# A change to a kernel

A Trainium2 kernel in raw Bass. Each change is traced through the code before it is run; then its result is given, and at the end why.

## The inputs

From the reference program:

~~~python
D_MODEL = 1024
BATCH = 1
SEQ = 256
DEPTH = 2
ML_HEADS = 4
ML_DIM = 128
ML_WIDTH = ML_HEADS * ML_DIM
ML_CHUNK = 64
CONV_W = 4
AT_HEADS = 8
AT_KV_HEADS = 2
AT_DIM = 64
AT_WIDTH = AT_HEADS * AT_DIM
KV_WIDTH = AT_KV_HEADS * AT_DIM
IDX_HEADS = 4
IDX_DIM = 64
TOPK_MAX = 256
Q_BLOCK = 128
ROPE_THETA = 500000.0
D_FF_DENSE = 2816
N_EXPERTS = 8
TOP_K_EXPERTS = 2
D_FF_EXPERT = 3584
ALPHA = (2 * DEPTH) ** 0.25
BETA = (8 * DEPTH) ** -0.25
LN_EPS = 1e-5
N_DENSE = (DEPTH + 1) // 2
N_MOE = DEPTH // 2
PROJ_SIZES = (ML_WIDTH, ML_WIDTH, ML_WIDTH, ML_WIDTH, ML_HEADS, ML_HEADS,
              AT_WIDTH, KV_WIDTH, KV_WIDTH, IDX_HEADS * IDX_DIM, IDX_DIM, IDX_HEADS)
D_IN_PROJ = sum(PROJ_SIZES)
kernel_name = "hybrid_mlstm_dsa_moe_deepnorm"
_drawn_inputs = setup_inputs
def setup_inputs(seed: int = 0) -> dict:
    key = jax.random.key(seed)
    ks = jax.random.split(key, 24)
    def nrm(k, shape, scale):
        return jax.random.normal(k, shape, jnp.float32) * scale
    return {
        "x": nrm(ks[0], (BATCH, SEQ, D_MODEL), 1.0),
        "w_in": nrm(ks[1], (DEPTH, D_MODEL, D_IN_PROJ), D_MODEL ** -0.5),
        "ml_conv_w": nrm(ks[2], (DEPTH, CONV_W, 2 * ML_WIDTH), CONV_W ** -0.5),
        "ml_conv_b": nrm(ks[3], (DEPTH, 2 * ML_WIDTH), 0.02),
        "ml_i_b": nrm(ks[4], (DEPTH, ML_HEADS), 0.1),
        "ml_f_b": 3.0 + jnp.linspace(0.0, 3.0, ML_HEADS, dtype=jnp.float32)[None, :] + nrm(ks[5], (DEPTH, ML_HEADS), 0.1),
        "ml_norm_g": 1.0 + nrm(ks[6], (DEPTH, ML_WIDTH), 0.02),
        "idx_k_norm_g": 1.0 + nrm(ks[7], (DEPTH, IDX_DIM), 0.02),
        "idx_k_norm_b": nrm(ks[8], (DEPTH, IDX_DIM), 0.02),
        "w_out": nrm(ks[9], (DEPTH, D_MODEL, D_MODEL), BETA * D_MODEL ** -0.5),
        "ln1_g": 1.0 + nrm(ks[10], (DEPTH, D_MODEL), 0.02),
        "ln1_b": nrm(ks[11], (DEPTH, D_MODEL), 0.02),
        "ln2_g": 1.0 + nrm(ks[12], (DEPTH, D_MODEL), 0.02),
        "ln2_b": nrm(ks[13], (DEPTH, D_MODEL), 0.02),
        "ffn_w_gate": nrm(ks[14], (N_DENSE, D_MODEL, D_FF_DENSE), D_MODEL ** -0.5),
        "ffn_w_up": nrm(ks[15], (N_DENSE, D_MODEL, D_FF_DENSE), D_MODEL ** -0.5),
        "ffn_w_down": nrm(ks[16], (N_DENSE, D_FF_DENSE, D_MODEL), BETA * D_FF_DENSE ** -0.5),
        "moe_w_router": nrm(ks[17], (N_MOE, D_MODEL, N_EXPERTS), D_MODEL ** -0.5),
        "moe_b_router": nrm(ks[18], (N_MOE, N_EXPERTS), 0.01),
        "moe_w_gate": nrm(ks[19], (N_MOE, N_EXPERTS, D_MODEL, D_FF_EXPERT), D_MODEL ** -0.5),
        "moe_w_up": nrm(ks[20], (N_MOE, N_EXPERTS, D_MODEL, D_FF_EXPERT), D_MODEL ** -0.5),
        "moe_w_down": nrm(ks[21], (N_MOE, N_EXPERTS, D_FF_EXPERT, D_MODEL), BETA * D_FF_EXPERT ** -0.5),
    }
def setup_inputs(seed=0):
    import zlib
    import numpy as np
    out = dict(_drawn_inputs(seed))
    spreads = {}
    factors = {'ml_conv_b': 7.637,
     'ml_i_b': 49.613,
     'ml_norm_g': 6.923,
     'idx_k_norm_g': 28.959,
     'idx_k_norm_b': 51.626,
     'moe_b_router': 13.079}
    for name, (base, spread) in spreads.items():
        noise = np.random.default_rng([zlib.crc32(name.encode()), seed]).standard_normal(out[name].shape)
        drawn = base * np.exp(spread * noise) if base else spread * noise
        out[name] = jnp.asarray(drawn.astype(out[name].dtype))
    for name, factor in factors.items():
        out[name] = (out[name] * factor).astype(out[name].dtype)
    return out
~~~

## The kernel

This version passes the check below. Parts that the changes do not touch are left out, as marked.

~~~python
from contextlib import ExitStack
import numpy as np
import concourse.bass as bass
from concourse import mybir
F32 = mybir.dt.float32
F32R = mybir.dt.float32r
I32 = mybir.dt.int32
U32 = mybir.dt.uint32
ALU = mybir.AluOpType
ACT = mybir.ActivationFunctionType
AX = mybir.AxisListType
P = 128
SEQ, D = 256, 1024
T = SEQ // P
KT = D // P
DEPTH = 2
ML_H, ML_D = 4, 128
ML_W = ML_H * ML_D
CONV = 4
AT_H, AT_KV, AT_D = 8, 2, 64
IDX_H = 4
# ... lines 22 to 27 left out
C_MQ, C_MK, C_MV, C_MO = 0, ML_W, 2 * ML_W, 3 * ML_W
C_GATE = 4 * ML_W
C_END = C_GATE + 2 * ML_H + AT_H * AT_D + 2 * AT_KV * AT_D + (IDX_H + 1) * AT_D + IDX_H
# ... lines 31 to 40 left out
CH = 512
# ... lines 42 to 69 left out
def build_program(nc, x, w_in, w_out, ffn_gate, ffn_up, ffn_down, w_router, b_router, moe_gate, moe_up, moe_down,
                  feat_params, row_params, ln_params, consts, out):
    with ExitStack() as ctx:
        def sb(name, shape, dt=F32):
# ... lines 74 to 76 left out
        def layer_sem(name):
            return [sem(f"{name}_{l}") for l in range(DEPTH)]
        x_tok = sb("x_tok", [P, T, D])
        xT = sb("xT", [P, KT, SEQ])
# ... lines 81 to 86 left out
        xs = sb("xs", [P, 2, KT, SEQ], F32R)
# ... lines 88 to 156 left out
        bank = [ctx.enter_context(nc.psum_tensor(f"bank{i}", [P, CH], F32)) for i in range(2)]
        hid_ps = ctx.enter_context(nc.psum_tensor("bank23", [P, T, CH], F32))
        bank += [hid_ps[:, t, :] for t in range(T)]
        bank += [ctx.enter_context(nc.psum_tensor(f"bank{i}", [P, CH], F32)) for i in range(4, 8)]
# ... lines 161 to 165 left out
        ones = cst[:, K_ONES:K_ONES + SEQ]
# ... lines 167 to 171 left out
        tile0_mm = sem("tile0_mm")
        xs_hi, xs_lo = sem("xs_hi"), sem("xs_lo")
        slot_full = [sem(f"slot_full{i}") for i in range(NSLOT)]
# ... lines 175 to 183 stand in the diff
        itr_mm, itr_ev = layer_sem("itr_mm"), layer_sem("itr_ev")
        idx_mm, idx_ev, idx_used = layer_sem("idx_mm"), layer_sem("idx_ev"), layer_sem("idx_used")
        atr_mm, atr_ev = layer_sem("atr_mm"), layer_sem("atr_ev")
        gate_row, gtr_mm, gtr_ev = layer_sem("gate_row"), layer_sem("gtr_mm"), layer_sem("gtr_ev")
        vo_mm, v_ev, o_ev, og_ok = layer_sem("vo_mm"), layer_sem("v_ev"), layer_sem("o_ev"), layer_sem("og_ok")
        mrow_mm, mls_mm, ml_e, ml_d, ml_p, num_mm, mix_ml = (
            layer_sem(n) for n in ("mrow_mm", "mls_mm", "ml_e", "ml_d", "ml_p", "num_mm", "mix_ml"))
        sc_mm, sc_max, sc_exp, ptr_mm, pt_ok, pv_mm, mix_at = (
            layer_sem(n) for n in ("sc_mm", "sc_max", "sc_exp", "ptr_mm", "pt_ok", "pv_mm", "mix_at"))
        mtr_mm, op_mm = layer_sem("mtr_mm"), layer_sem("op_mm")
        half_read = layer_sem("half_read")
        hi_ok, lo_ok, w_read = sem("hi_ok"), sem("lo_ok"), sem("w_read")
# ... lines 196 to 204 left out
        sel_ok, ga_mm, ga_hi, ga_lo, st_mm, st_ev, eo_lo, eo_hi, back_mm, y_add = (
            sem(n) for n in ("sel_ok", "ga_mm", "ga_hi", "ga_lo", "st_mm", "st_ev", "eo_lo", "eo_hi", "back_mm", "y_add"))
        def by_k(m, r0, c0, c1, k):
# ... lines 208 to 230 stand in the diff
                n_split += 1
                add(by_k(w_out[l], i * 2 * P, 0, D, 2), (lo_ok, n_split))
            if l == 0:
                FIRST_DENSE, SPLIT_DENSE = len(stream), n_split
                downs = []
                for c, w in DENSE:
                    for m in (ffn_gate[0], ffn_up[0]):
                        parts = [(0, 4), (CH, 4)] if w == CH else [(0, KT)]
                        for r0, k in parts:
                            n_split += 1
                            add(by_k(m, r0, c, c + w, k), (lo_ok, n_split))
                    for d in downs:
                        n_split += 1
                        add(d, (lo_ok, n_split))
                    v = ffn_down[0, c:c + w, :].rearrange("(p j) n -> p j n", p=P)
                    downs = [(v[:, j:j + 2, :], 2, D) for j in range(0, w // P, 2)]
                for d in downs:
                    n_split += 1
                    add(d, (lo_ok, n_split))
                N_DENSE = n_split - SPLIT_DENSE
        N_STREAM, N_SPLIT = len(stream), n_split
        def slot_view(s, k, n):
            return ring[:, s, 0:k * n].rearrange("p (k n) -> p k n", k=k)
        def chunk_view(n):
# ... lines 255 to 260 stand in the diff
        for j in range(TURN):
            for c in range(UNITS + 1):
                for part in ("gate", "up") if c < UNITS else ():
                    ORDER += [(j, c, part, 0), (j, c, part, 1)]
# ... lines 265 to 271 left out
        wd_v = moe_down.rearrange("a e (c p j) n -> p (a e) c j n", p=P, j=CH // P)
        class Run:
            def __init__(self, first, split0, shapes, it=0):
                self.first, self.split0, self.shapes, self.it = first, split0, shapes, it
            def raw(self, i):
                return ring[:, (self.first + i) % NSLOT, :]
            def parts(self, i):
                k, n = self.shapes[i % len(self.shapes)]
                return [split[:, (self.split0 + i) % NSPLIT, h, 0:k * n].rearrange("p (k n) -> p k n", k=k)
                        for h in range(2)]
            def wait_full(self, eng, i):
                n = self.first + i
# ... lines 284 to 292 stand in the diff
            return Run(N_STREAM, N_SPLIT, [(2, D) if o[2] == "down" else (4, CH) for o in ORDER], it)
        def dense_stops():
            i, stops = 0, []
            for c in range(len(DENSE) + 1):
                for part in ("gate", "up") if c < len(DENSE) else ():
                    n = 2 if DENSE[c][1] == CH else 1
                    stops.append((part, c, list(range(i, i + n))))
                    i += n
                if c:
                    n = 2 if DENSE[c - 1][1] == CH else 1
                    stops.append(("down", c - 1, list(range(i, i + n))))
                    i += n
            return stops
        def turn_stops(j):
            i, stops = j * PER_TURN // TURN, []
            for c in range(UNITS + 1):
                for part in ("gate", "up") if c < UNITS else ():
                    stops.append((part, c, [i, i + 1]))
                    i += 2
                if c:
                    stops.append(("down", c - 1, [i, i + 1]))
# ... lines 314 to 319 left out
        def _(sp):
            for t in range(T):
                sp.dma_start(x_tok[:, t], x[0, t * P:(t + 1) * P, :]).then_inc(in_x[t], 16)
            for n, (src, _, _, _) in enumerate(stream):
                if n >= NSLOT:
                    sp.wait_ge(*stream[n - NSLOT][3])
                sp.dma_start(chunk_view(n), src).then_inc(slot_full[n % NSLOT], 16)
            def turn(it, pair):
                for i, (j, c, part, half) in enumerate(ORDER):
                    e = bass.ds(pair * TURN + j, 1)
                    n = N_STREAM + i
                    if isinstance(it, int) and i < NSLOT:
                        sp.wait_ge(*stream[n - NSLOT][3])
                    else:
                        sp.wait_ge(lo_ok, it * PER_TURN + (N_SPLIT + i - NSLOT + 1))
                    if part == "down":
                        src, k, w = wd_v[:, e, c, 2 * half:2 * half + 2], 2, D
                    else:
                        m = wg_v if part == "gate" else wu_v
                        src, k, w = m[:, e, 4 * half:4 * half + 4, c * CH:(c + 1) * CH], 4, CH
# ... lines 340 to 354 left out
        def _(pool):
            pool.dma_start(ident, consts[:, K_ID:K_ID + P]).then_inc(in_ident, 16)
            pool.wait_ge(xt_ready, 2)
# ... lines 358 to 382 left out
        def _(pe):
            mm = nc.tensor.matmul
            tr = nc.tensor.transpose
            def x_transposes(stage):
                for t in range(T):
                    if stage:
                        pe.wait_ge(x_ready, (stage - 1) * T + t + 1)
# ... lines 390 to 392 left out
                    for h in range(2):
# ... lines 394 to 396 left out
                        i.then_inc(xt_mm, 1)
            def token_halves(l, n, banks, done, halves=(0, 1)):
                for half in halves:
                    wait_chunk(pe, n + half)
                    w = chunk_view(n + half)
                    for t in range(T):
                        for j in range(4):
                            i = mm(banks[t][:, :], xT[:, 4 * half + j, t * P:(t + 1) * P], w[:, j, :],
                                   start=half == 0 and j == 0, stop=half == 1 and j == 3)
                        if half:
# ... lines 407 to 424 stand in the diff
                    ah, al = a(kk)
                    mm(o, ah, hi[:, kk, cols], start=first and kk == 0, stop=False)
# ... lines 427 to 451 stand in the diff
                    for t in range(T):
                        i = tr(bank[0][:, f * SEQ + t * P:f * SEQ + (t + 1) * P],
                               att[:, t, A_IQ + f * P:A_IQ + (f + 1) * P], ident)
                i.then_inc(itr_mm[l], 1)
                pe.wait_ge(dup_ok[l], T)
# ... lines 457 to 463 stand in the diff
                    for t in range(T):
                        o = (0, P)[t]
                        i = mm(bank[h][:, o:o + (t + 1) * P], iqT[a:a + AT_D, h // 2, t * P:(t + 1) * P],
# ... lines 467 to 470 left out
                pe.wait_ge(qk_ev[l], 4)
                for f in range(4):
                    for t in range(T):
                        i = tr(bank[4 + f // 2][:, (f % 2) * SEQ + t * P:(f % 2) * SEQ + (t + 1) * P],
# ... lines 475 to 477 left out
                for g in range(AT_KV):
                    for t in range(T):
                        i = tr(bank[6][:, g * SEQ + t * P:g * SEQ + (t + 1) * P],
# ... lines 481 to 489 left out
                token_halves(l, c0 + 9, bank[0:2], vo_mm[l])
# ... lines 491 to 505 left out
                for h in range(ML_H):
# ... lines 507 to 515 left out
                    mm(d[1], mld[:, h, 2 * P:3 * P], one, start=False, stop=True).then_inc(num_mm[l], 1)
# ... lines 517 to 538 left out
                def values(h):
# ... lines 540 to 543 left out
                    o = slice(h * AT_D, (h + 1) * AT_D)
                    pT = probsT[:, h % 3]
                    mm(bank[4][:, o], pT[:, 0:P], att[:, 0, v:v + AT_D], start=True, stop=True)
                    mm(bank[5][:, o], pT[:, P:2 * P], att[:, 0, v:v + AT_D], start=True, stop=False)
                    mm(bank[5][:, o], pT[:, 2 * P:3 * P], att[:, 1, v:v + AT_D], start=False, stop=True
# ... lines 549 to 555 left out
                for h in range(AT_H + 4):
                    if h == 2:
                        token_halves(l, c0 + 11, bank[2:4], vo_mm[l], halves=(1,))
                    if h < AT_H:
                        scores(h)
                    if 2 <= h < AT_H + 2:
                        prob_transposes(h - 2)
                    if h >= 4:
                        values(h - 4)
# ... lines 565 to 577 stand in the diff
                        i = product(bank[g][:, :], run, q,
                                    lambda kk: [xs[:, m, 2 * q + kk, t * P:(t + 1) * P] for m in range(2)], 2,
                                    slice(c * CH, (c + 1) * CH), q == 0, q == 3)
                        if q == 3 and g < 3:
                            i.then_inc(op_mm[l], 1)
                    i.then_inc(w_read, 1)
# ... lines 584 to 588 left out
            def units(run, stops, base, n_units, tiles, x_of, width, first_gate=None, last_up=None):
                def transposes(u):
                    pe.wait_ge(h_ok, base + (u + 1))
# ... lines 592 to 597 left out
                for part, u, chunks in stops:
                    w = width(u)
                    if part == "down" and u == n_units - 1:
                        transposes(u)
                    if part == "gate":
                        pe.wait_ge(g_silu, base + u)
                    elif part == "up":
                        if u:
                            pe.wait_ge(ht_lo, base + u)
                        else:
                            pe.wait_ge(h_ok, base + u)
                    else:
                        pe.wait_ge(ht_lo, base + (u + 1))
                    for n, i in enumerate(chunks):
                        pe.wait_ge(lo_ok, run.count(i + 1))
                        k = run.shapes[i][0]
                        for t in range(tiles):
                            if part == "down":
                                for half in range(2):
                                    r = product(bank[4 + 2 * t + half][:, :], run, i,
                                                lambda kk: [hs[:, t, m, 2 * n + kk, :] for m in range(2)], k,
                                                slice(half * CH, (half + 1) * CH), u == 0 and n == 0,
# ... lines 620 to 622 left out
                            else:
                                r = product(bank[(0 if part == "gate" else 2) + t][:, 0:w], run, i,
                                            lambda kk: x_of(t, 4 * n + kk), k, slice(0, w), n == 0,
                                            n == len(chunks) - 1)
                        r.then_inc(w_read, 1)
                        if part == "gate" and n == 0 and u:
                            transposes(u - 1)
                    if part == "gate" and u == 0 and first_gate:
                        first_gate()
# ... lines 632 to 638 stand in the diff
            def router():
                pe.wait_ge(xt_ready, 12)
                pe.wait_ge(in_rows, 48)
                for t in range(T):
                    for k in range(KT):
                        i = mm(bank[0][:, t * NEXP:(t + 1) * NEXP], xT[:, k, t * P:(t + 1) * P], wr[:, k, :],
                               start=k == 0, stop=k == KT - 1)
                i.then_inc(rt_mm, 1)
                pe.wait_ge(rt_mask, 1)
                mm(bank[1][:, 0:8], triu, routed[:, 0, :], start=True, stop=True).then_inc(ga_mm, GA0)
                mm(bank[1][:, 8:16], ones[:, 0:P], routed[:, 0, :], start=True, stop=False)
                mm(bank[1][:, 8:16], triu, routed[:, 1, :], start=False, stop=True).then_inc(st_mm, ST0)
                mm(bank[1][:, 16:24], ones[:, 0:P], routed[:, 0, :], start=True, stop=False)
                mm(bank[1][:, 16:24], ones[:, 0:P], routed[:, 1, :], start=False, stop=True).then_inc(rk_mm, 1)
            def gather(E):
                pe.wait_ge(sel_ok, E * 2 + 1)
                for h in range(2):
                    for kk in range(4):
                        k = 4 * h + kk
                        for t in range(T):
                            i = mm(bank[6 + h][:, kk * P:(kk + 1) * P], x_tok[:, t, k * P:(k + 1) * P],
                                   sel[:, t, :], start=t == 0, stop=t == T - 1)
                    i.then_inc(ga_mm, 1)
            def experts(it, final=False):
                for j in range(TURN):
# ... lines 664 to 678 left out
                    for half in range(2):
                        pe.wait_ge((eo_lo, eo_hi)[half], E + 1)
                        for t in range(T):
                            mm(bank[BACK[2 * half + t]][:, :], selT[:, t, :], eo[:, half * CH:(half + 1) * CH],
# ... lines 683 to 700 left out
                experts(2 * TURNS - 1, final=True)
        @block.scalar
        def _(act):
# ... lines 704 to 719 stand in the diff
                act.wait_ge(ln_v[l], step + 1)
                fn(r, r, ACT.Exp, scale=-0.5).then_inc(rs_ok[l], 1)
            def norm_rsqrt(l, which):
                for t in range(T):
                    rsqrt_start(l, 2 + T * which + t, mv[:, t, 1:2], rs[:, t:t + 1])
            def split_hi(run, i):
                run.wait_full(act, i)
                if run.split0 + i >= NSPLIT:
                    act.wait_ge(w_read, run.count(i - NSPLIT + 1))
                k, n = run.shapes[i % len(run.shapes)]
# ... lines 730 to 745 stand in the diff
                           bias=feat[0:ML_H, l, PC_I:PC_I + 1]).then_inc(gate_ev[l], 1)
                        fn(gate[0:ML_H, 1, :], bank[4][0:ML_H, SEQ:2 * SEQ], ACT.Identity,
                           bias=feat[0:ML_H, l, PC_F:PC_F + 1]).then_inc(gate_ev[l], 1)
                        act.wait_ge(gate_ev[l], 2)
                        fn(gate[0:ML_H, 2, :], gate[0:ML_H, 1, :], ACT.Abs).then_inc(gate_ev[l], 1)
                        act.wait_ge(gate_ev[l], 3)
                        fn(gate[0:ML_H, 2, :], gate[0:ML_H, 2, :], ACT.Exp, scale=-1.0).then_inc(gate_ev[l], 1)
                        act.wait_ge(gate_ev[l], 4)
# ... lines 754 to 759 stand in the diff
                act.wait_ge(itr_mm[l], 2)
                copy(ikT, bank[1][:, 0:SEQ]).then_inc(itr_ev[l], 1)
                q_or_k(l, 2)
# ... lines 763 to 768 left out
                for b in range(3):
                    act.wait_ge(atr_mm[l], b + 1)
                    dst = aqT[:, 2 * b:2 * b + 2] if b < 2 else akT
                    copy(dst, bank[4 + b][:, :].rearrange("p (f s) -> p f s", f=2)).then_inc(atr_ev[l], 1)
                act.wait_ge(gtr_mm[l], 1)
                copy(gT, bank[7][:, 0:T * ML_H].rearrange("p (t h) -> p t h", t=T)).then_inc(gtr_ev[l], 1)
# ... lines 775 to 780 left out
                for t in range(T):
                    act.wait_ge(vo_mm[l], t + 1)
                    copy(v_tok[:, t], bank[t][:, :]).then_inc(v_ev[l], 1)
# ... lines 784 to 786 left out
                split_hi(out_run(l), 0)
                def mix_hi(g):
                    t, half, b = MIX_TR[g]
                    act.wait_ge(mtr_mm[l], g + 1)
                    copy(xs[:, 0, 4 * half:4 * half + 4, t * P:(t + 1) * P],
                         bank[b][:, :].rearrange("p (k n) -> p k n", k=4)).then_inc(xs_hi, 1)
# ... lines 793 to 810 left out
                split_hi(out_run(l), 3)
                for i in range(2):
                    split_hi(turn_run(0) if l else dense_run(), i)
                norm_rsqrt(l, 0)
                x_evacuate(2 * l + 1)
            def units(run, stops, base, n_units, tiles, width, last, first_gate=None, last_up=None):
                def hidden(u):
                    act.wait_ge(ht_mm, base + (u + 1))
                    w = width(u) // P
                    copy(hs[:, 0:tiles, 0, 0:w, :], hidden_banks(tiles, w)).then_inc(ht_hi, 1)
                for part, u, chunks in stops:
                    if part == "down" and u == n_units - 1:
                        hidden(u)
                    for n, i in enumerate(chunks):
                        if i + 2 < last:
                            split_hi(run, i + 2)
                        if part == "gate" and n == 0 and u:
                            hidden(u - 1)
                    if part == "gate":
                        act.wait_ge(w_read, run.count(chunks[-1] + 1))
# ... lines 831 to 834 left out
                    if part == "gate" and u == 0 and first_gate:
                        first_gate()
                    if part == "up" and u == n_units - 1 and last_up:
                        last_up()
# ... lines 839 to 844 stand in the diff
                for h in range(2):
                    act.wait_ge(ga_mm, E * 2 + (GA0 + h + 1))
                    copy(xs[:, 0, 4 * h:4 * h + 4, 0:P], bank[6 + h][:, :].rearrange("p (k n) -> p k n", k=4)
                         ).then_inc(ga_hi, 1)
            def experts(it, final=False):
                run = turn_run(it)
                for j in range(TURN):
                    E = it * TURN + j
                    more_to_come = not (final and j == TURN - 1)
                    def choice_transposed():
                        act.wait_ge(st_mm, E + (ST0 + 1))
                        copy(selT, bank[1][:, 0:SEQ].rearrange("p (t n) -> p t n", t=T)).then_inc(st_ev, 1)
                    units(run, turn_stops(j), it * (TURN * UNITS) + (len(DENSE) + j * UNITS), UNITS, 1,
                          lambda u: CH, PER_TURN if final else 2 * PER_TURN,
# ... lines 859 to 865 stand in the diff
            act.wait_ge(rt_diff, 1)
            fn(g2[:, :, 0:1], g2[:, :, 0:1], ACT.Exp).then_inc(rt_exp, 1)
            gathered_hi(0)
# ... lines 869 to 873 left out
            with act.If(again > 0):
                for i in range(2):
                    split_hi(turn_run(TURNS), i)
# ... lines 877 to 882 left out
        def _(dve):
            ts, tt, stt = nc.vector.tensor_scalar, nc.vector.tensor_tensor, nc.vector.scalar_tensor_tensor
# ... lines 885 to 893 left out
            def rsqrt_finish(l, n_step, v, r, a, b):
                dve.wait_ge(rs_ok[l], n_step + 1)
                link(stt(a, v, eps, r, ALU.add, ALU.mult))
                link(stt(b, a, -0.5, r, ALU.mult, ALU.mult))
                link(stt(r, b, 1.5, r, ALU.add, ALU.mult))
            def layer_norm(l, which, src, sums=None):
                for t in range(T):
                    s = [step(sums(t, h)) if sums else None for h in range(2)]
                    for h in range(2):
                        if sums:
                            after(s[h])
                        s[h] = step(nc.vector.bn_stats(stats[:, t, h, :], src[:, t, h * CH:(h + 1) * CH]))
# ... lines 906 to 908 left out
                for t in range(T):
                    c = slice(t, t + 1)
                    dve.wait_ge(var_ok[l], 3 + T * which + t)
                    rsqrt_finish(l, 2 + T * which + t, mv[:, t, 1:2], rs[:, c], nt[:, 0, c], nt[:, 1, c])
                    link(stt(x_tok[:, t], src[:, t], mv[:, t, 0:1], ln[:, 0], ALU.subtract, ALU.mult))
                    stt(x_tok[:, t], x_tok[:, t], rs[:, c], ln[:, 1], ALU.mult, ALU.add).then_inc(x_ready, 1)
                dve.wait_ge(x_ready, (2 * l + which + 1) * T)
            def split_lo(run, i):
                dve.wait_ge(hi_ok, run.count(i + 1))
                k, n = run.shapes[i % len(run.shapes)]
# ... lines 919 to 927 stand in the diff
            def rotate(l, h0, n):
                heads = att[:, :, A_Q:A_IW].rearrange("p t (h n) -> p t h n", n=AT_D)[:, :, h0:h0 + n]
                x1, x2 = heads[:, :, :, 0:ROT], heads[:, :, :, ROT:2 * ROT]
                table = [cst[:, a:a + T * ROT].rearrange("p (t r) -> p t r", t=T).unsqueeze(2)
                         .to_broadcast([P, T, n, ROT]) for a in (K_COS, K_SIN)]
                r = [b[:, :, 0:n, :] for b in rope]
                for i, (a, b) in enumerate(((x1, 0), (x2, 1), (x2, 0), (x1, 1))):
                    s = step(tt(r[i], a, table[b], ALU.mult))
                after(s)
                step(tt(x1, r[0], r[1], ALU.subtract))
                after(steps[0])
                tt(x2, r[2], r[3], ALU.add).then_inc(roped[l], 1)
                dve.wait_ge(roped[l], 1 if h0 else 2)
            def conv(l, half):
                dve.wait_ge(qk_ev[l], 2 * half + 2)
                f0 = half * ML_H
                for j in range(CONV):
                    for f in range(f0, f0 + ML_H):
                        w = feat[:, l, PC_W + f * CONV + j:PC_W + f * CONV + j + 1]
                        if j == 0:
                            s = step(ts(qk[:, f], pre[:, f, 0:SEQ], w, feat[:, l, PC_B + f:PC_B + f + 1],
                                        ALU.mult, ALU.add))
                        elif j < CONV - 1 or f < f0 + ML_H - 1:
                            after(s - ML_H + 1)
                            s = step(stt(qk[:, f], pre[:, f, j:j + SEQ], w, qk[:, f], ALU.mult, ALU.add))
# ... lines 953 to 972 left out
            def gates(l):
# ... lines 974 to 980 left out
                tt(r[2], r[3], r[1], ALU.add).then_inc(gate_row[l], 1)
            def choose(l):
                part = [slice(0, P), slice(P, 3 * P)]
# ... lines 984 to 996 left out
                for r in range(TOPK // 8):
                    src = iscore if r == 0 else left
# ... lines 999 to 1008 left out
            def mlstm(l):
                dve.wait_ge(gtr_ev[l], 2)
                for h in range(ML_H):
# ... lines 1012 to 1015 left out
                    stt(mld[:, h, SEQ:SEQ + P], causalT[:, SEQ:SEQ + P], gT[:, 1, h:h + 1], m[:, P:SEQ],
                        ALU.add, ALU.subtract).then_inc(ml_e[l], 1)
# ... lines 1018 to 1024 left out
            def mlstm_norm_start(l):
# ... lines 1026 to 1032 left out
                s = step(tt(rden, den, rden2, ALU.max))
# ... lines 1034 to 1037 left out
                link(tt(rden, rden, emT, ALU.max))
                link(nc.vector.reciprocal(rden, rden))
                link(tt(rden2, rden, rden, ALU.mult))
                tt(var[:, 0:T * ML_H], mv[:, :, 1], rden2.rearrange("p t h -> p (t h)"), ALU.mult
                   ).then_inc(var_ok[l], 1)
            def mlstm_norm_end(l):
# ... lines 1044 to 1046 left out
                link(tt(rs[:, :], rs[:, :], rden.rearrange("p t h -> p (t h)"), ALU.mult))
                for t in range(T):
                    for h in range(ML_H):
                        i = t * ML_H + h
                        s = step(ts(mix[:, t, h * ML_D:(h + 1) * ML_D], num[t][h], mv[:, i, 0:1], rs[:, i:i + 1],
                                    ALU.subtract, ALU.mult))
                dve.wait_ge(og_ok[l], T)
                after(s)
# ... lines 1055 to 1065 stand in the diff
                conv(l, 1)
                mlstm(l)
                def masked(h):
                    b = h % 3
# ... lines 1070 to 1072 left out
                    for t in range(T):
                        o = slice(0, P) if t == 0 else slice(P, 3 * P)
                        s = step(nc.vector.tensor_tensor_reduce(
                            out=probs[:, b, o], in0=bank[h % 3][:, o], in1=choice[:, o], scale=1.0, scalar=TAKEN,
                            op0=ALU.add, op1=ALU.max, accum_out=rmax[:, b, t:t + 1]))
# ... lines 1078 to 1084 left out
                split_lo(out_run(l), 0)
# ... lines 1086 to 1111 left out
                def residual(t, c):
# ... lines 1113 to 1115 left out
                    else:
                        dve.wait_ge(w_read, out_run(l).count(4))
                    half = x_tok[:, t, c * CH:(c + 1) * CH]
                    return stt(half, half, ALPHA, bank[g][:, :], ALU.mult, ALU.add)
                layer_norm(l, 0, x_tok, residual)
                if l:
                    split_lo(turn_run(0), 1)
            def units(run, stops, base, n_units, tiles, width, last, second_gate=None, last_up=None):
                def hidden(u):
                    dve.wait_ge(ht_hi, base + (u + 1))
                    w = width(u) // P
                    tt(hs[:, 0:tiles, 1, 0:w, :], hidden_banks(tiles, w), hs[:, 0:tiles, 0, 0:w, :].bitcast(F32),
                       ALU.subtract).then_inc(ht_lo, 1)
                for part, u, chunks in stops:
                    if part == "down" and u == n_units - 1:
                        hidden(u)
                    for n, i in enumerate(chunks):
                        if i + 2 < last:
                            split_lo(run, i + 2)
                        if part == "gate" and n == 0 and u:
                            hidden(u - 1)
                    if part == "up":
                        dve.wait_ge(g_silu, base + (u + 1))
                        dve.wait_ge(w_read, run.count(chunks[-1] + 1))
                        w = width(u)
                        for t in range(tiles):
                            i = tt(hid[:, t, 0:w], silu[:, t, 0:w], bank[2 + t][:, 0:w], ALU.mult)
                        i.then_inc(h_ok, 1)
                    if part == "gate" and u == 1 and second_gate:
                        second_gate()
# ... lines 1146 to 1160 stand in the diff
                    half = x_tok[:, t, c * CH:(c + 1) * CH]
                    return stt(half, half, ALPHA, bank[4 + 2 * t + c][:, :], ALU.mult, ALU.add)
                layer_norm(0, 1, x_tok, residual)
            def route():
                dve.wait_ge(rt_mm, 1)
                for t in range(T):
                    s = step(tt(lg[:, t], bank[0][:, t * NEXP:(t + 1) * NEXP], br[:], ALU.add))
# ... lines 1168 to 1171 left out
                tt(g2[:, :, 0:1], m8[:, :, 1:2], m8[:, :, 0:1], ALU.subtract).then_inc(rt_diff, 1)
# ... lines 1173 to 1180 left out
                tt(routed[:, :, :], oh[:, :, 0], oh[:, :, 1], ALU.add).then_inc(rt_mask, 1)
                dve.wait_ge(rt_exp, 1)
                link(ts(g2[:, :, 1:2], g2[:, :, 0:1], 1.0, None, ALU.add))
                link(nc.vector.reciprocal(g2[:, :, 1:2], g2[:, :, 1:2]))
                link(tt(g2[:, :, 2:3], g2[:, :, 0:1], g2[:, :, 1:2], ALU.mult))
# ... lines 1186 to 1207 left out
            def gathered_lo(E):
                for h in range(2):
                    dve.wait_ge(ga_hi, E * 2 + (h + 1))
                    k = slice(4 * h, 4 * h + 4)
                    tt(xs[:, 1, k, 0:P], bank[6 + h][:, :].rearrange("p (k n) -> p k n", k=4),
                       xs[:, 0, k, 0:P].bitcast(F32), ALU.subtract).then_inc(ga_lo, 1)
            def experts(it, pair, final=False):
                run = turn_run(it)
                for j in range(TURN):
# ... lines 1217 to 1222 left out
                    dve.wait_ge(w_read, run.count((j + 1) * PER_TURN // TURN))
                    nc.vector.tensor_copy(eo[:, CH:D], bank[5][:, :]).then_inc(eo_hi, 1)
                    dve.wait_ge(y_add, E * 4 + Y0)
                    for half in range(2):
                        for t in range(T):
                            g = 2 * half + t
                            dve.wait_ge(back_mm, E * 4 + (g + 1))
                            part = y[:, t, half * CH:(half + 1) * CH]
                            tt(part, part, bank[BACK[g]][:, :], ALU.add).then_inc(y_add, 1)
# ... lines 1232 to 1244 left out
            with dve.If(again > 0):
                ts(rank[:, :, :], rank[:, :, :], -float(P), None, ALU.add).then_inc(rank_ok, 1)
# ... lines 1247 to 1256 left out
_OUTS = [((1, SEQ, D), "float32")]
def kernel(x, w_in, ml_conv_w, ml_conv_b, ml_i_b, ml_f_b, ml_norm_g, idx_k_norm_g, idx_k_norm_b, w_out,
# ... lines 1259 to 1282 left out
    shape, dtype = _OUTS[0]
# ... lines 1284 to 1287 left out
~~~

## The check

Each version is built for the chip and then run in the instruction-level simulator with its race detector on. The run must end, and the outputs must be finite and agree with the reference within bounds. A version can fail by a data race, a semaphore race, a deadlock, NaN or inf, wrong values, a read of memory that it has not written, or a refusal by the build. The simulator fills memory that was never written with NaN and refuses most reads of bytes that still belong to an earlier tile.

## Change 1, to the kernel above

~~~diff
--- before.py
+++ after.py
@@ -175,9 +175,9 @@
         dstep = sem("dstep")
         xt_mm, xt_ready = sem("xt_mm"), sem("xt_ready")
         x_ready = sem("x_ready")
-        proj_mm, proj_ev = layer_sem("proj_mm"), layer_sem("proj_ev")
+        proj_t0, proj_ev = layer_sem("proj_t0"), layer_sem("proj_ev")
         gate_mm, gate_ev = layer_sem("gate_mm"), layer_sem("gate_ev")
-        qk_mm, qk_ev = layer_sem("qk_mm"), layer_sem("qk_ev")
+        qk_ev = layer_sem("qk_ev")
         conv_y, conv_ok = layer_sem("conv_y"), layer_sem("conv_ok")
         var_ok, ln_v, rs_ok = layer_sem("var_ok"), layer_sem("ln_v"), layer_sem("rs_ok")
         roped, dup_ok = layer_sem("roped"), layer_sem("dup_ok")
@@ -208,23 +208,23 @@
             return m[r0:r0 + k * P, c0:c1].rearrange("(k p) n -> p k n", p=P), k, c1 - c0
         DENSE = [(c, min(CH, FF_DENSE - c)) for c in range(0, FF_DENSE, CH)]
         UNITS = FF_EXPERT // CH
-        stream, FIRST_IN, FIRST_OUT = [], [], []
+        stream, FIRST_IN, FIRST_OUT, SPLIT_IN = [], [], [], []
         def add(chunk, read):
             stream.append((*chunk, read))
         n_split = 0
         for l in range(DEPTH):
             m = w_in[l]
             FIRST_IN.append(len(stream))
-            for c in range(2):
-                c0 = C_GATE + c * CH
-                add(by_k(m, 0, c0, c0 + CH, 4), (half_read[l], c + 1))
-                add(by_k(m, CH, c0, c0 + CH, 4), (proj_mm[l], 2 * (c + 1)))
-            add(by_k(m, 0, C_GATE + 2 * CH, C_END, KT), (proj_mm[l], 6))
-            for i in range(4):
-                add(by_k(m, 0, C_MQ + i * SEQ, C_MQ + (i + 1) * SEQ, KT), (qk_mm[l], i + 1))
+            SPLIT_IN.append(n_split)
+            parts = [by_k(m, r0, C_GATE + c * CH, C_GATE + (c + 1) * CH, 4) for c in range(2) for r0 in (0, CH)]
+            parts.append(by_k(m, 0, C_GATE + 2 * CH, C_END, KT))
+            parts += [by_k(m, 0, C_MQ + i * SEQ, C_MQ + (i + 1) * SEQ, KT) for i in range(4)]
+            for chunk in parts:
+                n_split += 1
+                add(chunk, (lo_ok, n_split))
             for c in range(2):
                 c0 = C_MV + c * CH
-                add(by_k(m, 0, c0, c0 + CH, 4), (half_read[l], c + 3))
+                add(by_k(m, 0, c0, c0 + CH, 4), (half_read[l], c + 1))
                 add(by_k(m, CH, c0, c0 + CH, 4), (vo_mm[l], 2 * (c + 1)))
             FIRST_OUT.append(len(stream))
             for i in range(4):
@@ -255,6 +255,7 @@
             return slot_view(n % NSLOT, stream[n][1], stream[n][2])
         def wait_chunk(eng, n):
             eng.wait_ge(slot_full[n % NSLOT], 16 * (n // NSLOT + 1))
+        XS_IN, XS_MIX, XS_DENSE = (0, 12), (4, 16), 8
         TURN = 2
         TURNS = NEXP // TURN
         ORDER = []
@@ -284,9 +285,13 @@
                 eng.wait_ge(slot_full[n % NSLOT], self.it * (16 * FILLS) + 16 * (n // NSLOT + 1))
             def count(self, i):
                 return self.it * PER_TURN + (self.split0 + i)
+        N_IN = 9
+        def in_run(l):
+            first = FIRST_IN[l]
+            return Run(first, SPLIT_IN[l], [c[1:3] for c in stream[first:first + N_IN]])
         def out_run(l):
             first = FIRST_OUT[l]
-            return Run(first, (0, N_SPLIT - 4)[l], [c[1:3] for c in stream[first:first + 4]])
+            return Run(first, SPLIT_IN[l] + N_IN, [c[1:3] for c in stream[first:first + 4]])
         def dense_run():
             return Run(FIRST_DENSE, SPLIT_DENSE, [stream[FIRST_DENSE + i][1:3] for i in range(N_DENSE)])
         def turn_run(it):
@@ -407,18 +412,6 @@
                             i.then_inc(done, 1)
                     if not half:
                         i.then_inc(half_read[l], 1)
-            def feature_pairs(l, n, first):
-                for pair in range(2):
-                    wait_chunk(pe, n + pair)
-                    w = chunk_view(n + pair)
-                    j = first + pair
-                    if j >= 2:
-                        pe.wait_ge(qk_ev[l], j - 1)
-                    for f in range(2):
-                        for k in range(KT):
-                            i = mm(bank[5 + j % 2][:, f * SEQ:(f + 1) * SEQ], w[:, k, f * P:(f + 1) * P],
-                                   xT[:, k, :], start=k == 0, stop=k == KT - 1)
-                    i.then_inc(qk_mm[l], 1)
             def product(o, run, i, a, k, cols, first, last):
                 hi, lo = run.parts(i)
                 for kk in range(k):
@@ -427,25 +420,47 @@
                     mm(o, ah, lo[:, kk, cols], start=False, stop=False)
                     r = mm(o, al, hi[:, kk, cols], start=False, stop=last and kk == k - 1)
                 return r
+            def split_columns(l, i, banks, first, last):
+                run = in_run(l)
+                k, w = run.shapes[i]
+                k0 = 0 if first else KT - k
+                pe.wait_ge(lo_ok, run.count(i + 1))
+                for t in range(T):
+                    r = product(banks[t][:, 0:w], run, i,
+                                lambda kk: [xs[:, m, k0 + kk, t * P:(t + 1) * P] for m in range(2)], k,
+                                slice(0, w), first, last)
+                    if last and t == 0:
+                        r.then_inc(proj_t0[l], 1)
+                r.then_inc(w_read, 1)
+            def feature_pairs(l, first):
+                run = in_run(l)
+                for j in range(first, first + 2):
+                    i = N_IN - 4 + j
+                    pe.wait_ge(lo_ok, run.count(i + 1))
+                    if j >= 2:
+                        pe.wait_ge(qk_ev[l], j - 1)
+                    hi, lo = run.parts(i)
+                    for f in range(2):
+                        o, cols = bank[5 + j % 2][:, f * SEQ:(f + 1) * SEQ], slice(f * P, (f + 1) * P)
+                        for k in range(KT):
+                            mm(o, hi[:, k, cols], xs[:, 0, k, :], start=k == 0, stop=False)
+                            mm(o, hi[:, k, cols], xs[:, 1, k, :], start=False, stop=False)
+                            r = mm(o, lo[:, k, cols], xs[:, 0, k, :], start=False, stop=k == KT - 1)
+                    r.then_inc(w_read, 1)
             def attention(l):
                 c0 = FIRST_IN[l]
+                pe.wait_ge(xs_lo, XS_IN[l] + 4)
+                for i in range(4):
+                    split_columns(l, i, bank[i // 2 * 2:i // 2 * 2 + 2], i % 2 == 0, i % 2 == 1)
+                pe.wait_ge(proj_ev[l], T)
                 pe.wait_ge(xt_ready, 4 * (l + 1))
-                for c in range(2):
-                    token_halves(l, c0 + 2 * c, bank[2 * c:2 * c + 2], proj_mm[l])
-                pe.wait_ge(proj_ev[l], T)
                 for m in range(2):
                     for t in range(T):
                         i = tr(bank[4][0:ML_H, m * SEQ + t * P:m * SEQ + (t + 1) * P],
                                att[:, t, m * ML_H:(m + 1) * ML_H], ident)
                 i.then_inc(gate_mm[l], 1)
-                wait_chunk(pe, c0 + 4)
-                for t in range(T):
-                    w = chunk_view(c0 + 4)
-                    for k in range(KT):
-                        i = mm(bank[t][:, 0:w.shape[2]], xT[:, k, t * P:(t + 1) * P], w[:, k, :],
-                               start=k == 0, stop=k == KT - 1)
-                    i.then_inc(proj_mm[l], 1)
-                feature_pairs(l, c0 + 5, 0)
+                split_columns(l, 4, bank[0:2], True, True)
+                feature_pairs(l, 0)
                 pe.wait_ge(proj_ev[l], 6)
                 pe.wait_ge(roped[l], 1)
                 for f in range(2):
@@ -457,7 +472,7 @@
                 for t in range(T):
                     i = tr(bank[1][:, t * P:(t + 1) * P], ikdup[:, t].rearrange("p c n -> p (c n)"), ident)
                 i.then_inc(itr_mm[l], 1)
-                feature_pairs(l, c0 + 7, 2)
+                feature_pairs(l, 2)
                 pe.wait_ge(itr_ev[l], 2)
                 for h in range(IDX_H):
                     a = AT_D * (h % 2)
@@ -565,13 +580,13 @@
                     if h == 5:
                         mix_transposes(0)
                     if h == 8:
-                        pe.wait_ge(xs_lo, 8 * l + 1)
+                        pe.wait_ge(xs_lo, XS_MIX[l] + 1)
                         mix_transposes(1)
-                pe.wait_ge(xs_lo, 8 * l + 2)
+                pe.wait_ge(xs_lo, XS_MIX[l] + 2)
                 run = out_run(l)
                 for q in range(4):
                     if q == 2:
-                        pe.wait_ge(xs_lo, 8 * l + 4)
+                        pe.wait_ge(xs_lo, XS_MIX[l] + 4)
                     pe.wait_ge(lo_ok, run.count(q + 1))
                     for g in range(4):
                         t, c = divmod(g, 2)
@@ -632,7 +647,7 @@
                     if part == "up" and u == n_units - 1 and last_up:
                         last_up()
             def dense():
-                pe.wait_ge(xs_lo, 8)
+                pe.wait_ge(xs_lo, XS_DENSE + 4)
                 units(dense_run(), dense_stops(), 0, len(DENSE), T,
                       lambda t, k: [xs[:, m, k, t * P:(t + 1) * P] for m in range(2)], lambda u: DENSE[u][1])
                 x_transposes(2)
@@ -704,16 +719,19 @@
             copy = nc.scalar.copy
             def fn(out_, in_, f, **kw):
                 return nc.scalar.activation(out_, in_, f, **kw)
-            def x_evacuate(stage):
-                for t in range(T):
-                    for h in range(2):
-                        act.wait_ge(xt_mm, 4 * stage + 2 * t + h + 1)
-                        src = bank[4 + 2 * t + h][:, :].rearrange("p (k n) -> p k n", k=4)
-                        k = slice(4 * h, 4 * h + 4)
-                        if stage == 1:
-                            copy(xs[:, 0, k, t * P:(t + 1) * P], src).then_inc(xs_hi, 1)
-                        else:
-                            copy(xT[:, k, t * P:(t + 1) * P], src).then_inc(xt_ready, 1)
+            def x_evacuate(stage, then=None):
+                def evacuate(part, signal):
+                    for t in range(T):
+                        for h in range(2):
+                            act.wait_ge(xt_mm, 4 * stage + 2 * t + h + 1)
+                            copy(part[:, 4 * h:4 * h + 4, t * P:(t + 1) * P],
+                                 bank[4 + 2 * t + h][:, :].rearrange("p (k n) -> p k n", k=4)).then_inc(signal, 1)
+                if stage < 3:
+                    evacuate(xs[:, 0], xs_hi)
+                if then:
+                    then()
+                if stage != 1:
+                    evacuate(xT, xt_ready)
             def rsqrt_start(l, step, v, r):
                 act.wait_ge(var_ok[l], step + 1)
                 fn(r, v, ACT.Ln, bias=eps).then_inc(ln_v[l], 1)
@@ -730,16 +748,28 @@
                 copy(run.parts(i)[0], run.raw(i)[:, 0:k * n].rearrange("p (k n) -> p k n", k=k)).then_inc(hi_ok, 1)
             def q_or_k(l, first):
                 for j in range(first, first + 2):
-                    act.wait_ge(qk_mm[l], j + 1)
+                    act.wait_ge(w_read, in_run(l).count(N_IN - 3 + j))
                     copy(pre[:, 2 * j:2 * j + 2, CONV - 1:], bank[5 + j % 2][:, :].rearrange("p (f s) -> p f s", f=2)
                          ).then_inc(qk_ev[l], 1)
+                    if j == 0:
+                        split_hi(in_run(l), 8)
             def attention(l):
+                run = in_run(l)
+                for i in (2, 3):
+                    split_hi(run, i)
                 for g in range(6):
                     c, t = divmod(g, 2)
                     w = min(CH, AW - c * CH)
-                    act.wait_ge(proj_mm[l], g + 1)
+                    if t == 0:
+                        act.wait_ge(proj_t0[l], c + 1)
+                    else:
+                        act.wait_ge(w_read, run.count((2, 4, 5)[c]))
                     copy(att[:, t, c * CH:c * CH + w], bank[g % 4][:, 0:w]).then_inc(proj_ev[l], 1)
+                    if g == 1:
+                        split_hi(run, 4)
+                        split_hi(run, 5)
                     if g == 3:
+                        split_hi(run, 6)
                         act.wait_ge(gate_mm[l], 1)
                         act.wait_ge(in_const, 32)
                         fn(gate[0:ML_H, 0, :], bank[4][0:ML_H, 0:SEQ], ACT.Identity,
@@ -754,6 +784,7 @@
                         fn(gate[0:ML_H, 2, :], gate[0:ML_H, 2, :], ACT.Ln, bias=cst[0:ML_H, K_ONES:K_ONES + 1]
                            ).then_inc(gate_ev[l], 1)
                 rsqrt_start(l, 0, var[:, 0:T], rs[:, 0:T])
+                split_hi(run, 7)
                 q_or_k(l, 0)
                 act.wait_ge(itr_mm[l], 1)
                 copy(iqT, bank[0][:, :].rearrange("p (f s) -> p f s", f=2)).then_inc(itr_ev[l], 1)
@@ -839,6 +870,8 @@
             def dense():
                 run = dense_run()
                 units(run, dense_stops(), 0, len(DENSE), T, lambda u: DENSE[u][1], N_DENSE)
+                for i in range(2):
+                    split_hi(in_run(1), i)
                 norm_rsqrt(0, 1)
                 x_evacuate(2)
             def gathered_hi(E):
@@ -859,7 +892,8 @@
                           choice_transposed, (lambda: gathered_hi(E + 1)) if more_to_come else None)
                     act.wait_ge(w_read, run.count((j + 1) * PER_TURN // TURN))
                     copy(eo[:, 0:CH], bank[4][:, :]).then_inc(eo_lo, 1)
-            x_evacuate(0)
+            x_evacuate(0, lambda: split_hi(in_run(0), 0))
+            split_hi(in_run(0), 1)
             attention(0)
             dense()
             attention(1)
@@ -919,9 +953,16 @@
                 hi, lo = run.parts(i)
                 tt(lo, run.raw(i)[:, 0:k * n].rearrange("p (k n) -> p k n", k=k), hi.bitcast(F32), ALU.subtract
                    ).then_inc(lo_ok, 1)
+            def x_lo(base):
+                for g in range(4):
+                    t, h = divmod(g, 2)
+                    dve.wait_ge(xs_hi, base + g + 1)
+                    k, n = slice(4 * h, 4 * h + 4), slice(t * P, (t + 1) * P)
+                    tt(xs[:, 1, k, n], bank[4 + g][:, :].rearrange("p (k n) -> p k n", k=4),
+                       xs[:, 0, k, n].bitcast(F32), ALU.subtract).then_inc(xs_lo, 1)
             def mix_lo(l, g):
                 t, half, b = MIX_TR[g]
-                dve.wait_ge(xs_hi, 8 * l + g + 1)
+                dve.wait_ge(xs_hi, XS_MIX[l] + g + 1)
                 k, n = slice(4 * half, 4 * half + 4), slice(t * P, (t + 1) * P)
                 tt(xs[:, 1, k, n], bank[b][:, :].rearrange("p (k n) -> p k n", k=4),
                    xs[:, 0, k, n].bitcast(F32), ALU.subtract).then_inc(xs_lo, 1)
@@ -1055,11 +1096,17 @@
                 step(tt(mix[:, 0, 0:ML_W], mix[:, 0, 0:ML_W], og[:, 0], ALU.mult))
                 tt(mix[:, 1, 0:ML_W], mix[:, 1, 0:ML_W], og[:, 1], ALU.mult).then_inc(mix_ml[l], 1)
             def attention(l):
+                x_lo(XS_IN[l])
+                run = in_run(l)
+                for i in range(l, 7):
+                    split_lo(run, i)
                 link(nc.vector.memset(pre[:, :, 0:CONV - 1], 0.0))
                 dve.wait_ge(proj_ev[l], 6)
                 index_norm(l)
                 rotate(l, (A_IQ - A_Q) // AT_D, IDX_H + 1)
+                split_lo(run, 7)
                 gates(l)
+                split_lo(run, 8)
                 rotate(l, 0, AT_H + AT_KV)
                 conv(l, 0)
                 choose(l)
@@ -1146,15 +1193,11 @@
                     if part == "up" and u == n_units - 1 and last_up:
                         last_up()
             def dense():
-                for g in range(4):
-                    t, h = divmod(g, 2)
-                    dve.wait_ge(xs_hi, 4 + g + 1)
-                    k, n = slice(4 * h, 4 * h + 4), slice(t * P, (t + 1) * P)
-                    tt(xs[:, 1, k, n], bank[4 + g][:, :].rearrange("p (k n) -> p k n", k=4),
-                       xs[:, 0, k, n].bitcast(F32), ALU.subtract).then_inc(xs_lo, 1)
+                x_lo(XS_DENSE)
                 run = dense_run()
                 split_lo(run, 1)
                 units(run, dense_stops(), 0, len(DENSE), T, lambda u: DENSE[u][1], N_DENSE)
+                split_lo(in_run(1), 0)
                 def residual(t, c):
                     if c == 0:
                         dve.wait_ge(*((tile0_mm, 1), (w_read, run.count(N_DENSE)))[t])
~~~

### Trace

1. Hunks in diff order.
 - Semaphores: `proj_mm` becomes `proj_t0`; `qk_mm` goes.
 - Stream: nine input chunks per layer get release `(lo_ok, n_split)`; V/O chunks use `half_read` at `c + 1`.
 - `XS_IN, XS_MIX, XS_DENSE`; `in_run`; new `out_run` base.
 - PE: old `feature_pairs` removed; `split_columns` (banks 0-3) and new `feature_pairs` (banks 5, 6) read `split` and `xs`; `xs_lo` waits renumbered.
 - ACT: `x_evacuate` may read banks 4-7 twice, into `xs` and `xT`; more `split_hi`; waits on `proj_t0` and `w_read`.
 - DVE: `x_lo`; `split_lo` for chunks 0-8; one for layer 1 inside `dense`.

2. Split numbering. `SPLIT_IN[0]` = 0, input chunks are 0-8, output chunks 9-12, and `SPLIT_DENSE` = 13. With FF 2816, DENSE has five units of 512 and one of 256. Gate and up give 5*4+2 = 22 chunks, downs 5*2+1 = 11, so `N_DENSE` = 33. Then `SPLIT_IN[1]` = 46, output 55-58, `N_SPLIT` = 59. `out_run(1)` starts at 46+9 = 55, which equals the old `N_SPLIT - 4`. SP's turn waits use the same N_SPLIT. The numbers agree.

3. Does each counter step once per chunk, in order? ACT calls `split_hi` 0, 1, then 2, 3, then 4, 5 at g = 1, 6 at g = 3, 7 before `q_or_k`, 8 after its j = 0. DVE does 0-6, 7, 8. For layer 1 ACT does 0 and 1 in `dense`, and DVE does 0 in `dense` and then `range(l, 7)` from 1. PE increments `w_read` after chunks 0-4, 5, 6, 7, 8. All three sequences run 0 to 8, ahead of the output run.

4. Could the splits deadlock? NSPLIT stands in a left-out line; two, the tight value suggested by the `i + 2` prefetch, is tried.
 - `split_hi(2)` waits `w_read` 1, which needs `lo_ok` 1 and `xs_lo` 4; both come from DVE with hi 0 and the four hi copies.
 - `split_hi(3)` waits 2. g = 0 waits `proj_t0` 1; g = 1 waits `count(2)` = 2.
 - `split_hi(4)` and `(5)` wait 3 and 4, which PE reaches using hi 2 and 3. At g = 3, `split_hi(6)` waits 5, chunk 4 done; PE needs `proj_ev` 2 (g = 0, 1 past), `xt_ready` and `lo_ok` 5. No wait on a later ACT action is found.
 - g = 4 waits `proj_t0` 3; g = 5 waits `count(5)` = 5. DVE's `proj_ev` 6 follows, then the index norm releases ACT's `rsqrt_start`. `split_hi(7)` waits 6, and `split_hi(8)` waits 7, which PE's j = 1 reaches without `qk_ev`.
 - PE's j = 2 waits `qk_ev` 1 and `lo_ok` 8; j = 3 waits 2 and 9. The body of `gates` is left out, but it ends by raising `gate_row`, and in DVE's queue it still stands between the two `rotate` calls, now behind `split_lo(run, 7)`. No cycle is visible.

5. Layer 1's prefetch: `split_hi(in_run(1), 0)` waits `w_read` 46-2+1 = 45, and chunk 1 waits 46, the last dense chunk. PE reaches both before the layer norm. DVE's `split_lo(in_run(1), 0)` then needs only hi 0 and does not block the residual.

6. Slot reuse. SP reloads an input slot at its `lo_ok`, which follows ACT's raw read through `hi_ok`, and DVE's own read. PE no longer reads those raw slots. For V/O, `token_halves` is now called only for them, so its half-0 increments number 1 and 2, matching `c + 1`. `vo_mm` is unchanged. Each `slot_full` wait is passed before its slot can be refilled.

7. `xs` counts: stage 0 gives 1-4, mix of layer 0 5-8, stage 1 9-12, stage 2 13-16, mix of layer 1 17-20. Bases 0, 4, 8, 12, 16 match for both `xs_hi` and `xs_lo`. Overwrites of `xs` follow PE transposes (`mtr_mm`, `xt_mm`) issued after its last `xs` read; the Trainium skill says matmuls complete in program order, so the old reads are over.

8. `xt_ready` stays four per stage 0, 2, 3: 4, 8, 12, matching attention's `4 * (l + 1)` and the router's 12. Pool's wait for 2 now comes after `split_hi(0)`, which needs only SP's first chunk. Nothing there waits on Pool's later work.

9. Arithmetic. Chunk 0 uses k0 = 0, start true; chunk 1 uses k0 = 8-4 = 4, stop true. Chunk 4 has width 1100-1024 = 76, k = 8, 608 elements, smaller than a 2048-element part. `proj_t0` sits on t = 0's last matmul and `w_read` on t = 1's. `feature_pairs` forms hi·hi, hi·lo and lo·hi with weights stationary, 128 features by 256 tokens, into two halves of one bank sequentially. Operands are the F32R tensors that `product` already multiplies. The dropped lo·lo term is second-order; top-k choice could flip on a near tie, but nothing printed shows one.

10. Bank reuse. PE overwrites bank 4 with gate transposes only after `xt_ready`, so ACT's second read is over; DVE's `x_lo` reads ended at `xs_lo` + 4. Banks 5 and 6 are written later still. Chunk 4 reuses banks 0 and 1 after `proj_ev` 2. Writes are ordered.

11. Does ACT's second read collide with DVE? `evacuate(xT, xt_ready)` reads bank 4 after the four hi copies, while `x_lo` reads bank 4 after `xs_hi`. No semaphore orders these two reads. The Trainium skill says ScalarE and VectorE reads on one bank and quadrant at once also collide, so this is a real exposure. In stage 0 the slot wait for chunk 0 may separate them. In stage 2, by the skill's cycle formulas, an ACT read takes about 570 ns and a DVE one about 660 ns. ACT reaches bank 4 again near 2.28 µs; DVE finishes bank 4 near 1.23, bank 5 near 1.9, bank 6 near 2.55, bank 7 near 3.2. ACT returns to bank 6 near 3.42. The reads stay apart in time, though timing is not an ordering; they also conflict in no data.

12. Weighing. Counters, slots and write hazards close. The riskiest new access is ACT's second read of banks 4-7 beside `x_lo`; its writers are closed by `pe.wait_ge(xt_ready, 4 * (l + 1))`, and the read pair is separated only by queue distance. A detector that demands order between reads would report B; otherwise the version should run clean. A pass is the likelier forecast.

Verdict before the run: it passes the check (chance of passing: 69 in 100).

### Result

The version failed with a data race.

~~~text
PsumBankConflict: PSUM bank conflict (core 0): Activation READ(bank4) and the earlier DVE READ(bank4) both use PSUM bank 4, partitions 0-31, and nothing orders them: the earlier instruction is DVE instruction #1 and engine Activation is only synchronized with DVE instructions through #0.
Prior Instruction I-11842 : DVE TensorTensor wait:S[xs_hi]>=1 out=[dt.float32r@xs_set+2048:[[4096, 128], [256, 4], [1, 128]]] in=[dt.float32@bank4_set:[[512, 128], [1, 512]], dt.float32@xs_set:[[4096, 128], [256, 4], [1, 128]]] op=AluOpType.subtract  update:S[xs_lo]++1
Current Instruction I-9506 : ACT TensorCopy wait:S[xt_mm]>=1 out=[dt.float32@xT_set:[[2048, 128], [256, 4], [1, 128]]] in=[dt.float32@bank4_set:[[512, 128], [1, 512]]]  update:S[xt_ready]++1
~~~

## Trying a fix

Step 11 found it: the ACT copy that updates `xt_ready` rereads bank4 while DVE instruction #1, `x_lo`'s subtract updating `xs_lo`, may still read it; ACT is synchronized only through #0. The second pass must wait for each bank's `xs_lo` count, at stages 0 and 2.

~~~diff
--- before.py
+++ after.py
@@ -721,8 +721,10 @@
                 return nc.scalar.activation(out_, in_, f, **kw)
             def x_evacuate(stage, then=None):
-                def evacuate(part, signal):
+                def evacuate(part, signal, lo=None):
                     for t in range(T):
                         for h in range(2):
                             act.wait_ge(xt_mm, 4 * stage + 2 * t + h + 1)
+                            if lo is not None:
+                                act.wait_ge(xs_lo, lo + 2 * t + h + 1)
                             copy(part[:, 4 * h:4 * h + 4, t * P:(t + 1) * P],
                                  bank[4 + 2 * t + h][:, :].rearrange("p (k n) -> p k n", k=4)).then_inc(signal, 1)
@@ -732,5 +734,5 @@
                     then()
                 if stage != 1:
-                    evacuate(xT, xt_ready)
+                    evacuate(xT, xt_ready, XS_IN[stage // 2] if stage < 3 else None)
             def rsqrt_start(l, step, v, r):
                 act.wait_ge(var_ok[l], step + 1)
~~~

ACT waits for `xs_lo` 1 to 4 at stage 0 and 13 to 16 at stage 2, so each reread follows DVE's read of that bank. `x_lo` needs only the four `xs_hi` increments, already issued by ACT, so no cycle appears; stage 3 has no `x_lo` and no new wait. The remaining risk is a fault the first stop hid, in the new split order or bank reuse, or near-tie top-k values. A pass is likely. Chance of passing: 86 in 100.

The patched version passed the check.

The pass confirms that the new `xs_lo` waits close the reported conflict and cause no deadlock; the patched version was not run on a chip. The patch cures the fault: each second read of a bank now follows DVE's read of it. It gives up only the overlap of those two reads, and keeps both copies. Stage 3 makes no `xs` copy and stage 1 no second one, so no other printed place needs the wait.

## Why change 1 failed

The deciding rule is bank sharing, not stale data: ScalarE and VectorE may not be in one PSUM bank and quadrant at once, even when both only read. Before the change ACT read each bank once per stage, into `xs` at stage 1 or into `xT` otherwise. DVE read these banks only at stage 1, after `xs_hi`, so that pair was ordered. The change gives stages 0 and 2 a DVE read and a second ACT read.

The Trainium skill's PSUM page measures such read pairs as a `PSUM_COLLISION` with mostly wrong data, so a chip's results could be wrong whenever the two overlap. How often they would overlap was not measured.

The trace in hindsight. Step 11 found the exact pair and then let it go. It wrote that "No semaphore orders these two reads", cited the skill page on colliding reads, and closed with "The reads stay apart in time", from estimated read times of about 570 and 660 ns. The estimate assumed that DVE starts at once on the first `xs_hi` and is never held up between its reads after that. The code fixes neither, and the detector asks for an order. The step's remark that the reads "conflict in no data" misses the rule it had just cited.

Step 12 then allowed that "A detector that demands order between reads would report B", and still forecast a pass.

Step 10 holds for later PE writes: `xt_ready` and `xs_lo` protect those, and say nothing about ACT against DVE. The printed wait `act.wait_ge(xt_mm, 4 * stage + 2 * t + h + 1)`, with no wait on `xs_lo` before the second copy, was enough to settle the case.

To carry over. When a change adds an access to a PSUM bank that another engine also uses, look for a chain of semaphore waits that orders the two accesses, even if both are reads. Estimated timing does not supply one, and two unordered reads of one bank and quadrant by different engines count as a conflict.
